# Hybrid state-space, gated linear recurrence and MLP block, single core

A Trainium2 kernel in Tile, and a series of changes to it. Each change is traced through the code, then its result is given.

The kernel normalises the input, runs the projections, a chunked state-space scan and a gated linear recurrence, merges both branches and applies a gated MLP. Most products are split into high and low F32R parts and take three matmuls each, accumulated in PSUM. The large output products go through `seven`, which queues seven block products as events on numbered steps; `run` then emits each step's loads, splits, sums and products. Operands rotate through pools of fixed size (`ar` 22, `ar0` 8, `wq` 5, `br` 6, `pb` 8, and two each of `raw`, `whi` and `wlo`), and `pin` adds an issue order to some instructions. Most other ordering follows from the tracked reads and writes of each tile, DRAM tiles included, from the waits for slots, and from the order in which the code first writes the tiles of one tag.

## The inputs

The reference program's inputs, by name, type and shape:

~~~text
x: float32 [1, 1024, 1024]
norm1_w: float32 [1, 1024]
w_in: float32 [1, 1024, 9760]
b_branch_gate: float32 [1, 2048]
ssm_conv_w: float32 [1, 4, 3072]
ssm_conv_b: float32 [1, 3072]
ssm_dt_bias: float32 [1, 32]
ssm_a_log: float32 [1, 32]
ssm_d: float32 [1, 32]
ssm_norm_w: float32 [1, 2048]
w_out_ssm: float32 [1, 2048, 1024]
lru_conv_w: float32 [1, 4, 1280]
lru_conv_b: float32 [1, 1280]
lru_w_r: float32 [1, 10, 128, 128]
lru_b_r: float32 [1, 1280]
lru_w_i: float32 [1, 10, 128, 128]
lru_b_i: float32 [1, 1280]
lru_lambda: float32 [1, 1280]
w_out_lru: float32 [1, 1280, 1024]
w_out: float32 [1, 1024, 1024]
norm2_w: float32 [1, 1024]
w_ffn_in: float32 [1, 1024, 5632]
w_ffn_out: float32 [1, 2816, 1024]
norm_f_w: float32 [1024]
~~~

## The kernel

This version passes the check below. Parts that the changes do not touch are left out, as marked.

~~~python
from contextlib import ExitStack
import concourse.bass as bass
import concourse.tile as tile
from concourse import mybir
from concourse.masks import make_identity
from concourse._compat import with_exitstack
F32 = mybir.dt.float32
F32R = mybir.dt.float32r
AF = mybir.ActivationFunctionType
ALU = mybir.AluOpType
PSUM = bass.MemoryType.PSUM
DRAM = bass.MemoryType.DRAM
P = 128
D = 1024
T = 1024
H = T // 2
KD = D // P
NH = 32
NG = 4
HPG = NH // NG
HD = 64
NCH = T // P
DIN = 2048
NLRU = 10
LRUW = NLRU * P
FF = 2816
NFF = FF // P
EPS = 1e-6
C_GATE = 0
C_Z = 2048
C_X = 4096
C_B = 6144
C_C = 6656
C_DT = 7168
C_LX = 7200
C_LG = 8480
PJ_GATE = 0
PJ_Z = 16
PJ_X = 32
PJ_B = 48
PJ_C = 52
PJ_LX = 56
PJ_LG = 66
PARAM_SIZES = dict(
    n1=8, gb=16, cw=24 * 4, cb=24, dsk=16, snw=16, lcw=10 * 4, lcb=10, lbr=10, lbi=10, lam=10, n2=8, nf=8,
)
PARAM_OFF = {}
# ... lines 48 to 51 left out
NPARAM = _o
WARM = 12
NUNIT = 22
NPART = 2
NLAST = NFF - 8 * NPART
@with_exitstack
def hybrid_block(ctx, tc, xT, w_in, w_dt, w_os, w_ol, w_o, w_fi, w_fo, w_fl, lru_w, params, heads, out):
    nc = tc.nc
    V, S, G, PE = nc.vector, nc.scalar, nc.gpsimd, nc.tensor
    const = ctx.enter_context(tc.tile_pool(name="const", bufs=1))
    wpool = ctx.enter_context(tc.tile_pool(name="wpool", bufs=2, reuse_waits="tile"))
    dram = ctx.enter_context(tc.tile_pool(name="dram", bufs=1, space=DRAM))
    def load(dst, src):
        return nc.sync.dma_start(out=dst, in_=src)
    def store(dst, src):
        nc.sync.dma_start(out=dst, in_=src)
    pinned = {}
    def pin(ins):
        e = ins.ins.engine
        if e in pinned:
            tc.add_manual_dep(
                ins.ins,
                pinned[e],
                mybir.DependencyInfo(mybir.DependencyClass.NoSync, mybir.DependencyReason.DATA),
                reason="order",
            )
        pinned[e] = ins.ins.name
    def split(hi, lo, src):
        ins = S.copy(hi, src)
        V.tensor_tensor(lo, src, hi.bitcast(F32), op=ALU.subtract)
        return ins
    def split_scaled(hi, lo, src, col):
        S.activation(hi, src, AF.Copy, scale=col)
        V.scalar_tensor_tensor(lo, src, col, hi.bitcast(F32), op0=ALU.mult, op1=ALU.subtract)
    raw_gates = 4
    last_gates = 4
# ... lines 88 to 90 left out
    def x_tiles(g, b):
        return [PJ_X + g * 4 + b * 2 + j for j in range(2)]
    def z_tiles(g, b):
        return [PJ_Z + g * 4 + b * 2 + j for j in range(2)]
# ... lines 95 to 97 left out
    for g in range(NG):
        n = 2 if g < 2 else 1
        fills[g, 0] = x_tiles(g, 1) + z_tiles(g, 0) + [PJ_GATE + gate_next + i for i in range(n)]
        gate_next += n
        if g < NG - 1:
            fills[g, 1] = [PJ_B + g + 1, PJ_C + g + 1] + x_tiles(g + 1, 0) + z_tiles(g, 1)
        else:
            fills[g, 1] = z_tiles(g, 1) + [PJ_GATE + i for i in range(gate_next, 16 - last_gates)]
        order += fills[g, 0] + fills[g, 1]
    for j in range(NLRU):
        order += [PJ_LX + j, PJ_LG + j]
    order += [PJ_GATE + i for i in range(16 - last_gates, 16)]
    wseq = [(w_in[f], KD) for f in order]
    wseq_in = len(wseq)
    wo_order = [list(range(KD)), [4, 0, 5, 1, 6, 2, 7, 3]]
    wseq += [(w_o[d], KD) for h in range(2) for d in wo_order[h]]
    wseq_out = len(wseq)
    wready = []
    wnext = [0]
    wstop = [wseq_in]
    def prefetch_w(parts=1):
# ... lines 119 to 122 left out
        raw = wpool.tile([P, kt, P], F32, name="raw", tag="raw", bufs=2)
        hi = wpool.tile([P, kt, P], F32R, name="whi", tag="whi")
        lo = wpool.tile([P, kt, P], F32R, name="wlo", tag="wlo")
# ... lines 126 to 130 left out
    def next_w(n=1):
        i = wnext[0]
        wnext[0] = i + 1
        while len(wready) < min(i + 1 + n, wstop[0]):
            prefetch_w()
        w = wready[i]
        wready[i] = None
        return w
    def mm3(ps, wts, xs, ks=None):
        n = len(xs)
        for i in ks if ks is not None else range(n):
            wh, wl = wts(i)
            xh, xl = xs[i]
            PE.matmul(ps, wh, xh, start=i == 0, stop=False)
            PE.matmul(ps, wl, xh, start=False, stop=False)
            PE.matmul(ps, wh, xl, start=False, stop=i == n - 1)
    def rms_scale(dst, sq, ps, scale, eps):
        ps = ps[:, : sq.shape[-1]]
        PE.matmul(ps, ones, sq, start=True, stop=True)
        S.activation(dst, ps, AF.Sqrt, bias=eps, scale=scale)
        V.reciprocal(dst, dst)
    def rms_scale_soon(dst, parts, ps, scale, eps):
# ... lines 153 to 162 left out
        r = const.tile([P, 4], F32, name="rms", tag="rms", bufs=4)[:, :nb]
# ... lines 164 to 171 left out
    def unit(pool, dt_=F32R, name="un"):
        return pool.tile([P, 2, H], dt_, name=name, tag="un")
    def act_pair(pool, src):
        u = unit(pool)
        hi, lo = u[:, 0, :], u[:, 1, :]
        split(hi, lo, src)
        return hi, lo
    def temp(name="tm", dt_=F32):
        return tp.tile([P, H], dt_, name=name, tag="tm")
    def load_half(src, name="ld"):
        t_ = temp(name)
        load(t_, src)
        return t_
    par = const.tile([P, NPARAM], F32, name="par")
    load(par, params)
    prefetch_w(2)
    def pcol(name, i=0):
        o = PARAM_OFF[name] + i
        return par[:, o : o + 1]
    def psl(name):
        return par[:, PARAM_OFF[name] : PARAM_OFF[name] + PARAM_SIZES[name]]
    ident = const.tile([P, P], F32, name="ident")
    make_identity(nc, ident)
    ones = const.tile([P, P], F32, name="ones")
    V.memset(ones, 1.0)
    epst = const.tile([P, 2], F32, name="epst")
    V.memset(epst[:, 0:1], EPS)
    V.memset(epst[:, 1:2], 4.0 * EPS)
    tri = const.tile([P, P], F32, name="tri")
    G.memset(tri, 1.0)
    G.affine_select(out=tri, in_=tri, pattern=[[1, P]], compare_op=ALU.is_ge, fill=0.0, base=0, channel_multiplier=-1)
    ustr = const.tile([P, P], F32, name="ustr")
    G.memset(ustr, 1.0)
    G.affine_select(out=ustr, in_=ustr, pattern=[[-1, P]], compare_op=ALU.is_gt, fill=0.0, base=0, channel_multiplier=1)
    with tc.tile_pool(name="warm", bufs=1, space=PSUM) as wp_:
        wps = wp_.tile([P, P], F32, name="wps")
        for _ in range(WARM):
            PE.matmul(wps, ones, ones, start=True, stop=True)
    half = const.tile([P, 16 + 96 + 24 + 20], F32, name="half")
# ... lines 211 to 217 left out
    hb = const.tile([P, 2, NH], F32, name="hb")
    anat = const.tile([P, NH], F32, name="anat")
    lsp = const.tile([P, NLRU], F32, name="lsp")
    cc = const.tile([P, NLRU], F32, name="cc")
    ncc = const.tile([P, NLRU], F32, name="ncc")
    cs_d = dram.tile([2, P, P], F32, name="cs_d")
    ecs_d = dram.tile([2, P, P], F32, name="ecs_d")
    gate_d = [dram.tile([P, T], F32, name=f"gate_d{i}") for i in range(16)]
    yn_d = [dram.tile([P, T], F32, name=f"yn_d{i}") for i in range(16)]
    yl_d = [dram.tile([P, T], F32, name=f"yl_d{i}") for i in range(NLRU)]
    res_d = [dram.tile([P, T], F32, name=f"res_d{i}") for i in range(KD)]
    ty_d = [dram.tile([P, T], F32, name=f"ty_d{i}") for i in range(16)]
    tl_d = [dram.tile([P, T], F32, name=f"tl_d{i}") for i in range(8)]
    t_d = [dram.tile([P, T], F32, name=f"t_d{i}") for i in range(8 * NPART)]
    act_d = [dram.tile([P, T], F32, name=f"act_d{i}") for i in range(NFF)]
    def row(t_):
        return t_.rearrange("p a b -> p (a b)")
    def t_store(pool, src, dst, k, swap=False):
        u1, u2 = unit(pool, F32, "tu"), unit(pool, F32, "tu")
        for u, i in ((u1, k), (u2, k + 4)):
# ... lines 238 to 251 left out
    with ExitStack() as st1:
        cst = st1.enter_context(tc.tile_pool(name="cst", bufs=1, reuse_waits="tile", side="right"))
        dt = cst.tile([P, NCH, NH], F32, name="dt")
        cs = cst.tile([P, NCH, NH], F32, name="cs")
        dec = cst.tile([P, NCH, NH], F32, name="dec")
        etot = cst.tile([P, NCH, NH], F32, name="etot")
        hnp = st1.enter_context(tc.tile_pool(name="hnp", bufs=1, reuse_waits="tile", side="right"))
        pp = st1.enter_context(tc.tile_pool(name="pp", bufs=2, space=PSUM))
        hn = [
            [(hnp.tile([P, H], F32R, name=f"hnh{h}{k}"), hnp.tile([P, H], F32R, name=f"hnl{h}{k}")) for k in range(KD)]
            for h in range(2)
        ]
        def proj_tile():
            return pp.tile([P, T], F32, name="pj", tag="pj")
        st_dt = ExitStack()
        dtf = st_dt.enter_context(tc.tile_pool(name="dtp", bufs=1, reuse_waits="tile")).tile([P, T], F32, name="dtf")
        with tc.tile_pool(name="n1p", bufs=1, reuse_waits="tile") as n1p:
            xr = [[n1p.tile([P, H], F32, name=f"xr{h}{k}") for k in range(KD)] for h in range(2)]
            xw = [
                [
                    (n1p.tile([P, H], F32R, name=f"xh{h}{k}"), n1p.tile([P, H], F32R, name=f"xl{h}{k}"))
# ... lines 273 to 276 left out
            rs1 = [n1p.tile([P, H], F32, name=f"rs1{h}") for h in range(2)]
# ... lines 278 to 283 left out
            def parts(h, k):
# ... lines 285 to 292 left out
                else:
                    sq = n1p.tile([P, H], F32, name="sq1", bufs=3)
                    S.activation(sq, x, AF.Square)
                    G.tensor_tensor(rs1[h], rs1[h], sq, op=ALU.add)
            def raw_gate(ps, w, h):
                mm3(ps[:, hcol[h]], lambda k: (w[0][:, k, :], w[1][:, k, :]), xw[h])
            def raw_gate_out(i, ps, h):
                gt = n1p.tile([P, H], F32, name="sq1", bufs=3)
                V.tensor_tensor(gt, ps[:, hcol[h]], rs1[h], op=ALU.mult)
                S.activation(gt, gt, AF.Tanh, bias=hgb[:, i : i + 1], scale=0.5)
                store(gate_d[i][:, hcol[h]], gt)
            def normalise(h, ks):
                for k in ks:
                    V.scalar_tensor_tensor(xr[h][k], xr[h][k], pcol("n1", k), rs1[h], op0=ALU.mult, op1=ALU.mult)
                    S.copy(hn[h][k][0], xr[h][k])
                    (V if k % 2 else G).tensor_tensor(
                        hn[h][k][1], xr[h][k], hn[h][k][0].bitcast(F32), op=ALU.subtract
                    )
            def scale(h):
                rms_scale_soon(rs1[h], [rs1[h]], sp1.tile([P, H], F32, name="nps"), 1.0 / D, epst[:, 0:1])
            with tc.tile_pool(name="sps1", bufs=2, space=PSUM) as sp1:
                pss = [proj_tile(), proj_tile(), sp1.tile([P, T], F32, name="pj2", bufs=1)]
# ... lines 315 to 338 left out
            stack = const.tile([P, NH], F32, name="stack")
# ... lines 340 to 342 left out
            wdt = n1p.tile([P, KD, NH], F32, name="wdt")
            load(wdt, w_dt)
            ps = proj_tile()
            for h in range(2):
# ... lines 347 to 349 left out
                S.copy(dtf[:, hcol[h]], ps[:, hcol[h]])
        def project(done):
            wh, wl = next_w()
            ps = proj_tile()
            for h in range(2):
                for q in range(2):
# ... lines 356 to 363 left out
                    yield
        def project_now(done):
            for _ in project(done):
                pass
        load(hb, heads.rearrange("a h -> (a h)").partition_broadcast(P).rearrange("p (a h) -> p a h", a=2))
        flat = lambda t_: t_.rearrange("p c h -> p (c h)")
        with tc.tile_pool(name="spp", bufs=1, reuse_waits="tile") as spp, tc.tile_pool(
            name="spps", bufs=1, space=PSUM
        ) as spps:
            def softplus(dst, x, n, nm):
                e = spp.tile([P, n], F32, name=f"spe{nm}")
                z = spp.tile([P, n], F32, name=f"spz{nm}")
                w = spp.tile([P, n], F32, name=f"spw{nm}")
# ... lines 377 to 388 left out
            def dt_parts():
                pin(S.activation(anat, hb[:, 1, :], AF.Exp))
                dps = spps.tile([P, NCH, NH], F32, name="p0")
                for c in range(NCH):
                    PE.matmul(dps[:, c, :], dtf[:, c * P : (c + 1) * P], stack, start=True, stop=True)
                dtx = spp.tile([P, NCH, NH], F32, name="dtx")
                V.tensor_tensor(dtx, dps, hb[:, 0:1, :].to_broadcast([P, NCH, NH]), op=ALU.add)
                softplus(flat(dt), flat(dtx), NCH * NH, "d")
                dA = spp.tile([P, NCH, NH], F32, name="dA")
# ... lines 398 to 401 left out
                csT = spp.tile([P, 2, P], F32, name="csT")
                ecsT = spp.tile([P, 2, P], F32, name="ecsT")
                p4 = spps.tile([P, 2, P], F32, name="p0")
# ... lines 405 to 410 left out
                p1 = spps.tile([P, 256], F32, name="p1")
                PE.matmul(p1, tri, dAf, start=True, stop=True)
                S.copy(flat(cs), p1)
                p2 = spps.tile([P, 256], F32, name="p2")
                PE.matmul(p2, ustr, dAf, start=True, stop=True)
                S.activation(flat(dec), p2, AF.Exp)
                p3 = spps.tile([P, 256], F32, name="p1")
# ... lines 418 to 420 left out
            nlam = spp.tile([P, NLRU], F32, name="nlam")
# ... lines 422 to 425 left out
        st_dt.close()
        def conv(dst, ps, taps, bias):
            S.activation(dst, ps, AF.Identity, bias=bias, scale=taps[3])
            for s in (1, 2, 3):
                pin(
                    V.scalar_tensor_tensor(
                        dst[:, s:], ps[:, : T - s], taps[3 - s], dst[:, s:], op0=ALU.mult, op1=ALU.add
                    )
                )
        with ExitStack() as ssm:
            sp = ssm.enter_context(tc.tile_pool(name="ssm", bufs=2, reuse_waits="tile"))
            sps = ssm.enter_context(tc.tile_pool(name="sps", bufs=1, space=PSUM))
            def conv_silu(dst, ps, ch):
                conv(dst, ps, [hcw[:, ch * 4 + j : ch * 4 + j + 1] for j in range(4)], hcb[:, ch : ch + 1])
                th = sp.tile([P, T], F32, name="th", bufs=1)
                S.activation(th, dst, AF.Tanh)
                V.scalar_tensor_tensor(dst, th, 1.0, dst, op0=ALU.add, op1=ALU.mult)
            xs, zs, bc = {}, {}, {}
            def x_done(f):
                i = f - PJ_X
                k = (i // 4, i % 4 // 2)
                def done(ps):
                    if i % 2 == 0:
                        xs[k] = sp.tile([P, 2, T], F32, name="xs", bufs=4)
                    conv_silu(xs[k][:, i % 2, :], ps, i)
                return done
            def z_done(f):
                i = f - PJ_Z
                def done(ps):
                    z = zs[i] = sp.tile([P, T], F32, name="zs", bufs=3)
                    S.activation(z, ps, AF.Tanh, scale=0.5)
                    V.scalar_tensor_tensor(z, z, 1.0, ps, op0=ALU.add, op1=ALU.mult)
                return done
            def gate_done(f):
                i = f - PJ_GATE
                def done(ps):
                    gt = sp.tile([P, T], F32, name="gt", bufs=1)
                    S.activation(gt, ps, AF.Tanh, bias=hgb[:, i : i + 1], scale=0.5)
                    store(gate_d[i], gt)
                return done
            def b_done(f):
                g = f - PJ_B
                def done(ps):
                    Bf = sp.tile([P, T], F32, name="Bf", bufs=1)
                    conv_silu(Bf, ps, 16 + g)
                    bc[g] = [Bf, None]
                return done
            def transpose_b(g):
                Bt = [sp.tile([P, NCH, P], F32R, name=n, bufs=1) for n in ("Bth", "Btl")]
                bc[g][1] = Bt
                for q in range(2):
                    bps = sps.tile([P, 4, P], F32, name="tr")
                    for c in range(4):
                        PE.transpose(bps[:, c, :], bc[g][0][:, (q * 4 + c) * P : (q * 4 + c + 1) * P], ident)
                    split(Bt[0][:, q * 4 : q * 4 + 4, :], Bt[1][:, q * 4 : q * 4 + 4, :], bps)
            def c_done(f):
                g = f - PJ_C
                def done(ps):
                    Bf = bc[g][0]
                    Cf = sp.tile([P, T], F32, name="Cf")
                    conv_silu(Cf, ps, 20 + g)
                    CBm = sp.tile([P, NCH, P], F32, name="CBm")
                    for q in range(2):
                        cps = sps.tile([P, 4, P], F32, name="tr")
# ... lines 490 to 497 left out
            def fill_of(f):
                for base, d in ((PJ_C, c_done), (PJ_B, b_done), (PJ_X, x_done), (PJ_Z, z_done), (PJ_GATE, gate_done)):
                    if f >= base:
                        yield from project(d(f))
                        return
            def fill_all(fs):
                for f in fs:
                    yield from fill_of(f)
            def wide(t_, g, b, c, n):
                h0 = g * HPG + b * 4
                return t_[:, c, h0 : h0 + 4].unsqueeze(2).to_broadcast([P, 4, n])
            def fetch(g, b, c):
                h0 = (c % 4) * NH + g * HPG + b * 4
                csb = sp.tile([P, 4, P], F32, name="csb")
                load(csb, cs_d[c // 4, h0 : h0 + 4].unsqueeze(0).to_broadcast([P, 4, P]))
                ecsb = None
                if c > 0:
                    ecsb = sp.tile([P, 2, P], F32, name="ecsb", bufs=3)
# ... lines 516 to 521 left out
            def ahead(g, b, c, csb):
# ... lines 523 to 525 left out
                E = sp.tile([P, 4, P], F32, name="E", bufs=2)
# ... lines 527 to 532 left out
                xps = sps.tile([P, 2, P], F32, name="tr")
                for j in range(2):
                    PE.transpose(xps[:, j, :], x[:, j, cs_], ident)
                xdt = sp.tile([P, 4, HD], F32, name="xdt", bufs=2)
# ... lines 537 to 540 left out
                if c < NCH - 1:
                    full = sp.tile([P, 4, HD], F32, name="xdd", bufs=1)
                    xdd = [sp.tile([P, 4, HD], F32R, name=n) for n in ("xddh", "xddl")]
# ... lines 544 to 547 left out
            def chunk(g, b, c, St, xdt, xdd, E, ecsb):
# ... lines 549 to 551 left out
                yb = sps.tile([P, 2, 2, P], F32, name="yb", bufs=2)
# ... lines 553 to 556 left out
                if c < NCH - 1:
                    spt = sps.tile([P, 4, HD], F32, name="st")
                    mm3(spt, lambda k: (Bt[0][:, c, :], Bt[1][:, c, :]), [xdd])
                    Sn = sp.tile([P, 4, HD], F32, name="Sn")
# ... lines 561 to 583 left out
                if c > 0:
                    t1 = sp.tile([P, 2, P], F32, name="t1")
# ... lines 586 to 589 left out
            def gate_and_norm(g, b):
# ... lines 591 to 598 left out
                if b == 0:
                    accs[g] = sp.tile([P, T], F32, name="acc", bufs=1)
                acc = accs[g]
                for c in hcol:
# ... lines 603 to 609 left out
                    nps = sps.tile([P, H], F32, name="st")
# ... lines 611 to 659 left out
        sp1 = ctx.enter_context(tc.tile_pool(name="sp1", bufs=5, reuse_waits="tile"))
        ar0 = ctx.enter_context(tc.tile_pool(name="ar0", bufs=8, reuse_waits="tile"))
        with tc.tile_pool(name="lru", bufs=1, reuse_waits="tile", side="right") as lp, tc.tile_pool(
            name="lps", bufs=2, space=PSUM
        ) as lps:
            u_, gl_ = {}, {}
            def lx_done(j):
                def done(ps):
                    u = lp.tile([P, T], F32, name="u", bufs=2)
                    conv(u, ps, [pcol("lcw", j * 4 + i) for i in range(4)], pcol("lcb", j))
                    uh = lp.tile([P, T], F32R, name="uh")
                    ul = lp.tile([P, T], F32R, name="ul")
                    split(uh, ul, u)
                    u_[j] = u, uh, ul
                return done
            def lg_done(j):
                def done(ps):
                    gl = lp.tile([P, T], F32, name="gl")
                    S.activation(gl, ps, AF.Gelu_apprx_tanh)
                    gl_[j] = gl
                return done
            def lru_gates(j):
                u, uh, ul = u_.pop(j)
                raw = lp.tile([P, 2, P], F32, name="lraw", bufs=2)
                load(raw, lru_w[:, j])
                gw = lp.tile([P, 2, P], F32R, name="lwh", bufs=2)
                gl = lp.tile([P, 2, P], F32R, name="lwl", bufs=2)
                split(gw, gl, raw)
                th = []
                for q, bname in ((0, hbr), (1, hbi)):
                    gp = lps.tile([P, T], F32, name="gp", tag="gp")
                    for c in hcol:
                        mm3(gp[:, c], lambda k: (gw[:, q, :], gl[:, q, :]), [(uh[:, c], ul[:, c])])
                    t_ = lp.tile([P, T], F32, name=f"lth{q}", bufs=2 - q)
                    S.activation(t_, gp, AF.Tanh, bias=bname[:, j : j + 1], scale=0.5)
                    th.append(t_)
                a = lp.tile([P, T], F32, name="a", bufs=2)
                S.activation(a, th[0], AF.Exp, bias=cc[:, j : j + 1], scale=cc[:, j : j + 1])
                S.activation(th[0], th[0], AF.Tanh, bias=ncc[:, j : j + 1], scale=ncc[:, j : j + 1])
                a2 = lp.tile([P, T], F32, name="a2")
# ... lines 700 to 720 left out
            def gate_done(i):
                def done(ps):
                    gt = lp.tile([P, T], F32, name="gl")
                    S.activation(gt, ps, AF.Tanh, bias=hgb[:, i : i + 1], scale=0.5)
                    S.dma_start(out=gate_d[i], in_=gt)
                return done
            for i in range(16 - last_gates, 16):
                project_now(gate_done(i))
    pb = ctx.enter_context(tc.tile_pool(name="pb", bufs=8, space=PSUM, reuse_waits="tile"))
    ar = ctx.enter_context(tc.tile_pool(name="ar", bufs=NUNIT, reuse_waits="tile"))
    br = ctx.enter_context(tc.tile_pool(name="br", bufs=6, reuse_waits="tile", side="right"))
    wq = ctx.enter_context(tc.tile_pool(name="wq", bufs=5, reuse_waits="tile", side="right"))
    keep = ctx.enter_context(tc.tile_pool(name="keep", bufs=1, reuse_waits="tile", side="right"))
    def bank():
        return pb.tile([P, H], F32, name="pbk", tag="pbk")
    def mm_act(ps, w, xs):
        mm3(ps, lambda k: (w[0][:, k, :], w[1][:, k, :]), xs)
    def temp2(name):
        return sp1.tile([P, H], F32, name=name, tag="ws1")
    def sumsq(acc, src, first):
        if first:
            S.activation(acc, src, AF.Square)
        else:
            sq = temp2("sq2")
            S.activation(sq, src, AF.Square)
            G.tensor_tensor(acc, acc, sq, op=ALU.add)
    blk = lambda t_: t_.rearrange("p (k c) -> p k c", c=P)
    def product(ps, w, xs, first, last):
        n = len(xs)
        for k in range(n):
            wh, wl = w[0][:, k, :], w[1][:, k, :]
            xh, xl = xs[k]
            PE.matmul(ps, wh, xh, start=first and k == 0, stop=False, skip_group_check=True)
            PE.matmul(ps, wl, xh, start=False, stop=False, skip_group_check=True)
            PE.matmul(ps, wh, xl, start=False, stop=last and k == n - 1, skip_group_check=True)
    N1, N2, N5, N3, N6, N7, N4 = range(7)
    CYC = 14
    events = {}
    def at(slot, f, *a):
        events.setdefault(slot, []).append((f, a))
    def run(slot):
        for f, a in events.pop(slot, ()):
            f(*a)
    def seven(c0_, act, tdf, w_of, out, pools=None, xpool=None, swap=False, done=None):
        pools = pools or {}
        wr, wop, xr_, xop, banks = {}, {}, {}, {}, {}
        def load_w(q, kh, g):
            if (q, kh) == (0, 0):
                t_ = wpool.tile([P, KD, P], F32, name="raw", tag="raw", bufs=2)
                t_ = t_.rearrange("p (a k) c -> p a k c", a=2)
            else:
                t_ = unit(pools.get((q, kh), ar), F32, "wr").rearrange("p a (k c) -> p a k c", c=P)
            for a in range(2):
                pin(load(t_[:, a], w_of(q * 4 + 2 * g + a, kh)))
            wr[q, kh, g] = t_
        def load_xop(n, kk):
            u = unit(xpool if xpool and n == N1 else ar, F32, "xr")
            src, o, h = {
                N2: (act, 4, 0), N5: (tdf, 0, 0), N3: (act, 4, 1), N1: (act, 0, 0),
                N6: (tdf, 4, 1), N7: (tdf, 0, 1), N4: (tdf, 4, 0),
            }[n]
            if swap and src is act:
                h = 1 - h
            for a in range(2):
                pin(load(u[:, a], src[o + 2 * kk + a][:, hcol[h]]))
            xr_[n, kk] = u
        def x_part(n, kk):
            hi, lo = (unit(xpool if xpool and n == N1 else ar, name=x) for x in ("xph", "xpl"))
            split(row(hi), row(lo), row(xr_.pop((n, kk))))
            xop.setdefault(n, []).extend((hi[:, a], lo[:, a]) for a in range(2))
        def w_sum(n, g):
            w = lambda q, kh: wr[q, kh, g]
            sub = lambda o, a, b: G.tensor_tensor(o, a, b, op=ALU.subtract)
            if n == 1:
                wr["s1", g] = unit(pools.get("s1", ar), F32, "ws").rearrange("p a (k c) -> p a k c", c=P)
                G.tensor_tensor(wr["s1", g], w(1, 0), w(1, 1), op=ALU.add)
            elif n == 2:
                sub(w(1, 0), w(0, 0), w(1, 0))
                sub(w(0, 0), wr["s1", g], w(0, 0))
            else:
                sub(w(0, 1), w(0, 1), w(0, 0))
        def w_part(n, g):
            key = {N2: (0, 1), N5: ("s1",), N3: (0, 1), N1: (0, 0), N6: (0, 0), N7: (1, 0), N4: (1, 1)}[n]
            hi, lo = (wpool.tile([P, 2, 4, P], F32R, name=x, tag=x) for x in ("whi", "wlo"))
            split(hi, lo, wr[(*key, g)])
            wop[n, g] = hi, lo
        def products(n, g):
            first, last = n in (N1, N2, N5), n in (N2, N3, N4)
            q, h = {N2: (0, 0), N5: (1, 1), N3: (0, 1), N1: (0, 0), N6: (0, 1), N7: (1, 1), N4: (1, 0)}[n]
            hi, lo = wop.pop((n, g))
            for a in range(2):
                p = 2 * g + a
                b = "x" if n == N2 else "v" if n in (N5, N3) else "u", p
                if first:
                    banks[b] = bank()
                product(banks[b], (hi[:, a], lo[:, a]), xop[n], first, last)
                d = q * 4 + p
                r, new = out(d, 1 - h if swap else h)
                if new and n in (N1, N5, N3, N4):
                    S.copy(r, banks[b])
                else:
                    V.tensor_tensor(r, r, banks[b], op=ALU.add)
                if done:
                    done(n, d)
        for g in range(2):
            at(c0_ - 4 + g, load_w, 0, 0, g)
            at(c0_ - 3 + g, load_w, 0, 1, g)
            at(c0_ - 2 + g, load_w, 1, 0, g)
            at(c0_ - 2 + g, load_w, 1, 1, g)
            for n in range(7):
                at(c0_ + 2 * n - 4 + g, load_xop, n, g)
                at(c0_ + 2 * n - 2 + g, x_part, n, g)
                at(c0_ + 2 * n + g - 1, w_part, n, g)
                at(c0_ + 2 * n + g, products, n, g)
            for n in range(1, 4):
                at(c0_ + n + g, w_sum, n, g)
        rank = {f: r for r, f in enumerate((load_xop, load_w, w_part, x_part, w_sum, products))}
        for s in events:
            events[s].sort(key=lambda e: rank.get(e[0], 0 if e[0] not in later else 9))
    later = set()
    res = []
    def out_res(i):
        def out(d, h):
            while len(res) < KD:
                res.append(unit(br if len(res) < 6 else wq, F32, "res"))
            return res[d][:, h, :], i == 0
        return out
    def load_gate(i):
        gt = unit(wq, F32, "gt")
        load(row(gt), gate_d[i])
        return gt
    def gate_res(d):
        gt = load_gate(d)
        V.scalar_tensor_tensor(row(res[d]), row(gt), 1.0, row(res[d]), op0=ALU.add, op1=ALU.mult)
    yo = []
    dw, dx = [], []
    def direct_load(i):
        t_ = wpool.tile([P, KD, P], F32, name="raw", tag="raw", bufs=2)
        for a in range(4):
            load(t_[:, 2 * a : 2 * a + 2], w_ol[i * 4 + a, :, 8:10])
        hi, lo = (wpool.tile([P, KD, P], F32R, name=x, tag=x) for x in ("whi", "wlo"))
        split(hi, lo, t_)
        dw.append((hi, lo))
    def direct_x(i):
        u = unit(ar0, F32, "dx")
        load(row(u), yl_d[8 + i])
        hi, lo = unit(ar0, name="dxh"), unit(ar0, name="dxl")
        split(row(hi), row(lo), row(u))
        dx.append((hi, lo))
    def direct(i):
        for a in range(4):
            yo.append(unit(ar0, F32, "yo"))
            for h in range(2):
                ps = bank()
                w = dw[i]
                product(
                    ps,
                    (w[0][:, 2 * a : 2 * a + 2], w[1][:, 2 * a : 2 * a + 2]),
                    [(x[0][:, h], x[1][:, h]) for x in dx],
                    True,
                    True,
                )
                S.copy(yo[-1][:, h, :], ps)
    mg = [[None] * KD for _ in range(2)]
    def merge(d, h):
        gt = temp2("gt")
        load(gt, gate_d[8 + d][:, hcol[h]])
        r, y = res[d][:, h, :], yo[d][:, h, :]
        V.scalar_tensor_tensor(y, gt, 1.0, y, op0=ALU.add, op1=ALU.mult)
        G.tensor_tensor(r, r, y, op=ALU.add)
        mg[h][d] = act_pair(ar, r)
    def merged(n, d):
        if n in (N2, N6, N7, N4):
            merge(d, int(n in (N2, N4)))
    DIR = 2 * CYC
    for i in range(2):
        seven(
            i * CYC,
            yn_d[8 * i : 8 * i + 8],
            ty_d[8 * i : 8 * i + 8],
            lambda d, kh, i=i: w_os[d, i, :, kh * 4 : kh * 4 + 4],
            out_res(i),
            xpool=ar0 if i == 0 else None,
        )
    seven(
        DIR + 4,
        yl_d[:8],
        tl_d,
        lambda d, kh: w_ol[d, :, kh * 4 : kh * 4 + 4],
        lambda d, h: (yo[d][:, h, :], False),
        swap=True,
        done=merged,
    )
    later |= {direct, gate_res}
    for i in range(2):
        at(DIR - 2 + i, direct_load, i)
        at(DIR - 2 + i, direct_x, i)
        at(DIR + 2 * i, direct, i)
    for d in range(KD):
        at(DIR + d, gate_res, d)
    for s in sorted(events):
        run(s)
    events.clear()
    pinned.clear()
    order = pin
    raws, wops = {}, {}
    def pair_load(n):
        raws[n] = []
        for q in range(2):
            raw = wpool.tile([P, KD, P], F32, name="raw", tag="raw", bufs=2)
            load(raw, w_fi[q * NFF + n])
            raws[n].append(raw)
    def pair_a1(n):
        hi = wpool.tile([P, KD, P], F32R, name="whi", tag="whi")
        lo = wpool.tile([P, KD, P], F32R, name="wlo", tag="wlo")
        order(split(hi, lo, raws[n][0]))
        wops[n] = {"a11": (hi[:, 0:4, :], lo[:, 0:4, :]), "a12": (hi[:, 4:8, :], lo[:, 4:8, :])}
    def pair_sums(n):
        g_, u_ = raws[n]
        s1 = sp1.tile([P, H], F32, name="ws1", tag="ws1")
        wops[n]["raw1"] = s1
        G.tensor_tensor(blk(s1), u_[:, 0:4, :], u_[:, 4:8, :], op=ALU.add)
        G.tensor_tensor(u_[:, 0:4, :], g_[:, 0:4, :], u_[:, 0:4, :], op=ALU.subtract)
        G.tensor_tensor(g_[:, 0:4, :], blk(s1), g_[:, 0:4, :], op=ALU.subtract)
        G.tensor_tensor(g_[:, 4:8, :], g_[:, 4:8, :], g_[:, 0:4, :], op=ALU.subtract)
    def pair_s1(n):
        hi, lo = (sp1.tile([P, H], F32R, name=x, tag="ws1") for x in ("ws1h", "ws1l"))
        order(split(hi, lo, wops[n].pop("raw1")))
        wops[n]["s1"] = blk(hi), blk(lo)
    def pair_s(n, q):
        hi, lo = unit(wq, name="wsh"), unit(wq, name="wsl")
        order(split(row(hi), row(lo), raws[n][q].rearrange("p k c -> p (k c)")))
        for i, name in enumerate((("s2", "s4"), ("s3", "a22"))[q]):
            wops[n][name] = blk(hi[:, i, :]), blk(lo[:, i, :])
    def t_parts(x, k, u1, u2, pool):
        V.tensor_tensor(u1[:, 0, :], u1[:, 1, :], u1[:, 0, :], op=ALU.subtract)
        V.tensor_tensor(u1[:, 1, :], u2[:, 1, :], u1[:, 1, :], op=ALU.subtract)
        V.tensor_tensor(u2[:, 1, :], u2[:, 1, :], u1[:, 0, :], op=ALU.subtract)
        V.tensor_tensor(u2[:, 0, :], u2[:, 0, :], u2[:, 1, :], op=ALU.subtract)
        for u, names in ((u1, ("t1", "t3")), (u2, ("t4", "t2"))):
            hi, lo = unit(pool, name="xth"), unit(pool, name="xtl")
            split(row(hi), row(lo), row(u))
            for i, name in enumerate(names):
                x[name][k] = hi[:, i, :], lo[:, i, :]
    wstop[0] = wseq_out
    rs2u = keep.tile([P, 2, H], F32, name="rs2")
# ... lines 967 to 969 left out
    for h in range(2):
        for i, d in enumerate(wo_order[h]):
# ... lines 972 to 992 left out
            elif d >= 4:
                x2["b22"][k] = act_pair(ar, b)
            else:
                t_parts(x2, k, bn[k], bn[k + 4], ar)
            if h == 1 and i == 0:
                rms_scale(rs2[0], rs2[0], bank(), 1.0 / D, epst[:, 0:1])
    pair_s(0, 0)
    def finish_pair(j, c0, c1):
        V.tensor_tensor(row(c0), row(c0), row(rs2u), op=ALU.mult)
        order(S.activation(row(c0), row(c0), AF.Silu))
        V.tensor_tensor(c1[:, 1, :], c1[:, 1, :], rs2[1], op=ALU.mult)
        V.tensor_tensor(row(c0), row(c0), row(c1), op=ALU.mult)
        store(act_d[j], row(c0))
    def first_pair():
        wo, x = wops[0], x2
        c0, c1 = unit(br, F32, "c0"), unit(br, F32, "c1")
        pu, px, pv, pw = bank(), bank(), bank(), bank()
        pair_load(1)
        product(pu, wo["a11"], x["b11"], True, False)
        product(px, wo["a12"], x["b21"], True, True)
        product(pv, wo["s4"], x["b22"], True, True)
        S.copy(c0[:, 0, :], pu)
        S.copy(c0[:, 1, :], pv)
        pair_s(0, 1)
        product(pw, wo["s1"], x["t1"], True, True)
        S.copy(c1[:, 1, :], pw)
        product(pu, wo["s2"], x["t2"], False, True)
        V.tensor_tensor(c0[:, 0, :], c0[:, 0, :], px, op=ALU.add)
        py = bank()
        product(py, wo["s3"], x["t3"], True, True)
        V.tensor_tensor(c0[:, 1, :], c0[:, 1, :], pw, op=ALU.add)
        pair_a1(1)
        pair_sums(1)
        rms_scale(rs2[1], rs2[1], bank(), 1.0 / D, epst[:, 0:1])
        V.tensor_tensor(c0[:, 1, :], c0[:, 1, :], pu, op=ALU.add)
        S.copy(c1[:, 0, :], py)
        V.tensor_tensor(c1[:, 1, :], c1[:, 1, :], py, op=ALU.add)
        pair_s1(1)
        pz = bank()
        product(pz, wo["a22"], x["t4"], True, True)
        V.tensor_tensor(c1[:, 1, :], c1[:, 1, :], pu, op=ALU.add)
        V.tensor_tensor(c1[:, 0, :], c1[:, 0, :], pu, op=ALU.add)
        V.tensor_tensor(c1[:, 0, :], c1[:, 0, :], pz, op=ALU.add)
        V.tensor_tensor(c1[:, 0, :], c1[:, 0, :], rs2[0], op=ALU.mult)
        pair_s(1, 0)
        pair_s(1, 1)
        finish_pair(0, c0, c1)
    def pair(n, nxt, pump):
        wo, x = wops.pop(n), x2
        raws.pop(n)
        c0, c1 = unit(br, F32, "c0"), unit(br, F32, "c1")
        prep = (lambda f, *a: f(nxt, *a)) if nxt is not None else (lambda f, *a: None)
        prep(pair_load)
        pu, pv, px = bank(), bank(), bank()
        product(pu, wo["a11"], x["b11"], True, False)
        order(S.copy(c0[:, 0, :], pu))
        pump()
        product(pv, wo["s1"], x["t1"], True, False)
        order(S.copy(c1[:, 1, :], pv))
        pump()
        product(pu, wo["s2"], x["t2"], False, False)
        order(S.copy(c0[:, 1, :], pu))
        prep(pair_a1)
        pump()
        product(px, wo["a12"], x["b21"], True, True)
        prep(pair_sums)
        V.tensor_tensor(c0[:, 0, :], c0[:, 0, :], px, op=ALU.add)
        pump()
        product(pu, wo["s3"], x["t3"], False, False)
        prep(pair_s1)
        V.tensor_tensor(c1[:, 1, :], c1[:, 1, :], pu, op=ALU.add)
        pump()
        product(pv, wo["s4"], x["b22"], False, True)
        V.tensor_tensor(c0[:, 1, :], c0[:, 1, :], pv, op=ALU.add)
        prep(pair_s, 0)
        pump()
        product(pu, wo["a22"], x["t4"], False, True)
        V.tensor_tensor(c1[:, 0, :], pu, rs2[0], op=ALU.mult)
        prep(pair_s, 1)
        pump()
        finish_pair(n, c0, c1)
    res = [None] * KD
    def load_res(d):
        res[d] = unit(br if d < 6 else wq, F32, "res2")
        pin(load(row(res[d]), res_d[d]))
    for i in range(NPART):
        seven(
            i * CYC,
            act_d[8 * i : 8 * i + 8],
            t_d[8 * i : 8 * i + 8],
            lambda d, kh, i=i: w_fo[d, :, i * 8 + kh * 4 : i * 8 + kh * 4 + 4],
            lambda d, h: (res[d][:, h, :], False),
            pools={"s1": wq, **({(1, 0): ar0} if i == 0 else {k: ar0 for k in ((0, 1), (1, 0), (1, 1))})},
        )
    for d in range(KD):
        at(-2 + d // 4 * 3, load_res, d)
    todo = []
    def pump():
        while todo:
            try:
                return next(todo[0])
            except StopIteration:
                todo.pop(0)
    def lead():
        for s in range(-4, 0):
            run(s)
            yield
    first_pair()
    for j in range(1, NFF):
        k = j - 6
        if 0 <= k < 8 * NPART and k % 8 < 4:
            todo.append(t_store(ar, act_d, t_d, k))
        if j == NFF - 1:
            todo.append(lead())
        pair(j, None if j == NFF - 1 else j + 1, pump)
    while todo:
        pump()
    wl, act = [], [[], []]
    def last_w(n):
        for i in range(len(wl), n):
            raw = sp1.tile([P, H], F32, name="wl", tag="ws1")
            load(raw, w_fl[i])
            wl.append(act_pair(ar, raw))
    def last_act(h, k):
        raw = sp1.tile([P, H], F32, name="al", tag="ws1")
        load(raw, act_d[8 * NPART + k][:, hcol[h]])
        act[h].append(act_pair(ar0 if h == 0 or k < 2 else ar, raw))
# ... lines 1120 to 1127 left out
    def w_last(d):
        def wts(k):
            b = d * nk + k
            c = slice(b % 4 * P, (b % 4 + 1) * P)
            return wl[b // 4][0][:, c], wl[b // 4][1][:, c]
        return wts
# ... lines 1134 to 1175 left out
def _tiles(w, cols):
    import numpy as np
    k = w.shape[0] // P
    return np.stack([w[:, c : c + P].reshape(k, P, P).transpose(1, 0, 2) for c in cols])
def _cols(v):
    return v.reshape(-1, P).T
# ... lines 1182 to 1228 left out
def build(arrays):
    import concourse.bacc as _bacc
    nc = _bacc.Bacc("TRN2", target_bir_lowering=False, num_devices=1)
    args = {
        k: nc.dram_tensor(f"in_{k}", v.shape, mybir.dt.from_np(v.dtype), kind="ExternalInput").ap()
        for k, v in arrays.items()
    }
    out = nc.dram_tensor("out_0", (KD, P, T), F32, kind="ExternalOutput").ap()
    with tile.TileContext(nc) as tc:
        hybrid_block(tc, out=out, **args)
    return nc
def kernel(**inputs):
    import numpy as np
    from concourse.bass_utils import run_bass_kernel_spmd as _run
    arrays = {k: np.ascontiguousarray(v) for k, v in _layout(inputs).items()}
    nc = build(arrays)
    r = _run(nc, [{f"in_{k}": v for k, v in arrays.items()}], core_ids=[0])
    o = r.results[0]["out_0"]
    return np.ascontiguousarray(o.reshape(D, T).T).reshape(1, T, D)
~~~

## The check

Each version is built for the chip and then run in the instruction-level simulator with its race detector on. The run must end, and the outputs must be finite and agree with the reference within bounds. A version can fail by a data race (a PSUM bank conflict among them), a semaphore race, a deadlock, NaN or inf, wrong values, a read of memory that it has not written, or a refusal by the build. The simulator fills memory that was never written with NaN and refuses most reads of bytes that still belong to an earlier tile. Tile gives a tile its slot at its first write; tiles of one tag take their slots in the order in which the code first writes them, while other ready work may be reordered; a deadlock over slots is found when the kernel is built.

## Change 1, to the kernel above

~~~diff
--- before.py
+++ after.py
@@ -761,7 +761,7 @@
     def run(slot):
         for f, a in events.pop(slot, ()):
             f(*a)
-    def seven(c0_, act, tdf, w_of, out, pools=None, xpool=None, swap=False, done=None):
+    def seven(c0_, act, tdf, w_of, out, pools=None, xpool=None, swap=False, done=None, more=None):
         pools = pools or {}
         wr, wop, xr_, xop, banks = {}, {}, {}, {}, {}
         def load_w(q, kh, g):
@@ -813,10 +813,12 @@
                 b = "x" if n == N2 else "v" if n in (N5, N3) else "u", p
                 if first:
                     banks[b] = bank()
-                product(banks[b], (hi[:, a], lo[:, a]), xop[n], first, last)
                 d = q * 4 + p
+                product(banks[b], (hi[:, a], lo[:, a]), xop[n], first, last and more is None)
+                if last and more:
+                    product(banks[b], *more(d, 1 - h if swap else h), False, True)
                 r, new = out(d, 1 - h if swap else h)
-                if new and n in (N1, N5, N3, N4):
+                if n in new:
                     S.copy(r, banks[b])
                 else:
                     V.tensor_tensor(r, r, banks[b], op=ALU.add)
@@ -842,23 +844,21 @@
     def out_res(i):
         def out(d, h):
             while len(res) < KD:
-                res.append(unit(br if len(res) < 6 else wq, F32, "res"))
-            return res[d][:, h, :], i == 0
+                res.append(unit(br if len(res) < 6 else ar, F32, "res"))
+            return res[d][:, h, :], (N1, N5, N3, N4) if i == 0 else ()
         return out
-    def load_gate(i):
-        gt = unit(wq, F32, "gt")
-        load(row(gt), gate_d[i])
-        return gt
     def gate_res(d):
-        gt = load_gate(d)
-        V.scalar_tensor_tensor(row(res[d]), row(gt), 1.0, row(res[d]), op0=ALU.add, op1=ALU.mult)
+        for h in range(2):
+            gt = temp2("gt")
+            load(gt, gate_d[d][:, hcol[h]])
+            V.scalar_tensor_tensor(res[d][:, h], gt, 1.0, res[d][:, h], op0=ALU.add, op1=ALU.mult)
     yo = []
     dw, dx = [], []
     def direct_load(i):
         t_ = wpool.tile([P, KD, P], F32, name="raw", tag="raw", bufs=2)
         for a in range(4):
             load(t_[:, 2 * a : 2 * a + 2], w_ol[i * 4 + a, :, 8:10])
-        hi, lo = (wpool.tile([P, KD, P], F32R, name=x, tag=x) for x in ("whi", "wlo"))
+        hi, lo = (unit(wq, name=x).rearrange("p a (k c) -> p (a k) c", c=P) for x in ("dwh", "dwl"))
         split(hi, lo, t_)
         dw.append((hi, lo))
     def direct_x(i):
@@ -867,20 +867,18 @@
         hi, lo = unit(ar0, name="dxh"), unit(ar0, name="dxl")
         split(row(hi), row(lo), row(u))
         dx.append((hi, lo))
-    def direct(i):
-        for a in range(4):
+    def two(d, h):
+        w, a = dw[d // 4], d % 4
+        return (w[0][:, 2 * a : 2 * a + 2], w[1][:, 2 * a : 2 * a + 2]), [(x[0][:, h], x[1][:, h]) for x in dx]
+    def out_yo(d, h):
+        while len(yo) <= d:
             yo.append(unit(ar0, F32, "yo"))
-            for h in range(2):
-                ps = bank()
-                w = dw[i]
-                product(
-                    ps,
-                    (w[0][:, 2 * a : 2 * a + 2], w[1][:, 2 * a : 2 * a + 2]),
-                    [(x[0][:, h], x[1][:, h]) for x in dx],
-                    True,
-                    True,
-                )
-                S.copy(yo[-1][:, h, :], ps)
+        return yo[d][:, h, :], (N1, N3, N4)
+    def direct():
+        for d in range(4, KD):
+            ps = bank()
+            product(ps, *two(d, 0), True, True)
+            S.copy(out_yo(d, 0)[0], ps)
     mg = [[None] * KD for _ in range(2)]
     def merge(d, h):
         gt = temp2("gt")
@@ -903,21 +901,22 @@
             xpool=ar0 if i == 0 else None,
         )
     seven(
-        DIR + 4,
+        DIR + 1,
         yl_d[:8],
         tl_d,
         lambda d, kh: w_ol[d, :, kh * 4 : kh * 4 + 4],
-        lambda d, h: (yo[d][:, h, :], False),
+        out_yo,
         swap=True,
         done=merged,
+        more=two,
     )
     later |= {direct, gate_res}
     for i in range(2):
         at(DIR - 2 + i, direct_load, i)
         at(DIR - 2 + i, direct_x, i)
-        at(DIR + 2 * i, direct, i)
+    at(DIR, direct)
     for d in range(KD):
-        at(DIR + d, gate_res, d)
+        at(DIR + 1 + d // 2, gate_res, d)
     for s in sorted(events):
         run(s)
     events.clear()
@@ -1081,7 +1080,7 @@
             act_d[8 * i : 8 * i + 8],
             t_d[8 * i : 8 * i + 8],
             lambda d, kh, i=i: w_fo[d, :, i * 8 + kh * 4 : i * 8 + kh * 4 + 4],
-            lambda d, h: (res[d][:, h, :], False),
+            lambda d, h: (res[d][:, h, :], ()),
             pools={"s1": wq, **({(1, 0): ar0} if i == 0 else {k: ar0 for k in ((0, 1), (1, 0), (1, 1))})},
         )
     for d in range(KD):
~~~

The change folds the two-tile product of `dw` and `dx` into the closing products of the third `seven` call, starts that call three slots earlier, and moves the `dw`, gate and last two `res` tiles to other pools. Two things are to be checked: whether `ar0` can give every `yo` tile a slot while `dx` is still to be read, and whether `ar` has room for two `res` tiles.

`ar0` has 8 slots. `direct_x` leaves four `dx` tiles there, read until the `two` products of N4. `direct` first writes `yo[4]` to `yo[7]`, which fills it, and the N1 copies need four more for `yo[0]` to `yo[3]`. N6, N7 and N4 accumulate into the "u" banks those copies must read first, so `dx` is never freed: one circle. `ar` holds the two `res` tiles: its peak in the third call, at `x_part` in step `c0_ + 3`, is 8 operands, 3 `xr`, 7 weights, 2 `mg` and 2 `res`, which is 22, equal to `NUNIT`.

A circle in `wpool` is met earlier. With `c0_` 29, `load_w(0, 0, g)` takes both `raw` slots in steps 25 and 26, and `direct_load`, appended after them in step 26, waits. They are freed by `w_part` of N6, steps 36 and 37. `w_part` of N1 fills both `whi` slots, which only the N1 products free. Those open `pbk` banks behind the four of `direct`, which reads `dw[1]`, still unloaded. No `yo` tile is written by then; the build stops at `raw`.

Verdict: it deadlocks.

Result: the version deadlocked.

~~~text
DeadlockException: Deadlock detected!
Tile raw_9609 (needed by I-9610, InstDMACopy from kernel.py::65) is waiting for a slot of tag 'raw' (without tag= or offset=, a tile's tag is its name) of pool 'wpool' (bufs=2); all of that tag's slots are held by raw_9567, raw_9606.
Tile whi_9792 (needed by I-9794, InstTensorCopy from kernel.py::80) is waiting for a slot of tag 'whi' (without tag= or offset=, a tile's tag is its name) of pool 'wpool' (bufs=2); all of that tag's slots are held by whi_9690, whi_9741.
Tile gt_10224 (needed by I-10225, InstDMACopy from kernel.py::65) is waiting for a slot of tag 'ws1' of pool 'sp1' (bufs=5); all of that tag's slots are held by gt_10204, gt_9877, gt_9904, gt_9957, gt_9984.
If the tiles on a line above must be live at the same time, raise bufs= for their tag or give some of them another tag.
[cut]
~~~

## Change 2, to the kernel above

~~~diff
--- before.py
+++ after.py
@@ -62,7 +62,7 @@
     wpool = ctx.enter_context(tc.tile_pool(name="wpool", bufs=2, reuse_waits="tile"))
     dram = ctx.enter_context(tc.tile_pool(name="dram", bufs=1, space=DRAM))
     def load(dst, src):
-        return nc.sync.dma_start(out=dst, in_=src)
+        nc.sync.dma_start(out=dst, in_=src)
     def store(dst, src):
         nc.sync.dma_start(out=dst, in_=src)
     pinned = {}
@@ -84,7 +84,7 @@
         S.activation(hi, src, AF.Copy, scale=col)
         V.scalar_tensor_tensor(lo, src, col, hi.bitcast(F32), op0=ALU.mult, op1=ALU.subtract)
     raw_gates = 4
-    last_gates = 4
+    last_gates = 2
     early = 6
     late = 2
     order = [PJ_GATE + i for i in range(raw_gates)]
@@ -771,7 +771,7 @@
             else:
                 t_ = unit(pools.get((q, kh), ar), F32, "wr").rearrange("p a (k c) -> p a k c", c=P)
             for a in range(2):
-                pin(load(t_[:, a], w_of(q * 4 + 2 * g + a, kh)))
+                load(t_[:, a], w_of(q * 4 + 2 * g + a, kh))
             wr[q, kh, g] = t_
         def load_xop(n, kk):
             u = unit(xpool if xpool and n == N1 else ar, F32, "xr")
@@ -782,7 +782,7 @@
             if swap and src is act:
                 h = 1 - h
             for a in range(2):
-                pin(load(u[:, a], src[o + 2 * kk + a][:, hcol[h]]))
+                load(u[:, a], src[o + 2 * kk + a][:, hcol[h]])
             xr_[n, kk] = u
         def x_part(n, kk):
             hi, lo = (unit(xpool if xpool and n == N1 else ar, name=x) for x in ("xph", "xpl"))
@@ -834,7 +834,7 @@
                 at(c0_ + 2 * n + g, products, n, g)
             for n in range(1, 4):
                 at(c0_ + n + g, w_sum, n, g)
-        rank = {f: r for r, f in enumerate((load_xop, load_w, w_part, x_part, w_sum, products))}
+        rank = {f: r for r, f in enumerate((load_w, load_xop, w_part, x_part, w_sum, products))}
         for s in events:
             events[s].sort(key=lambda e: rank.get(e[0], 0 if e[0] not in later else 9))
     later = set()
@@ -1074,7 +1074,7 @@
     res = [None] * KD
     def load_res(d):
         res[d] = unit(br if d < 6 else wq, F32, "res2")
-        pin(load(row(res[d]), res_d[d]))
+        load(row(res[d]), res_d[d])
     for i in range(NPART):
         seven(
             i * CYC,
@@ -1085,7 +1085,8 @@
             pools={"s1": wq, **({(1, 0): ar0} if i == 0 else {k: ar0 for k in ((0, 1), (1, 0), (1, 1))})},
         )
     for d in range(KD):
-        at(-2 + d // 4 * 3, load_res, d)
+        at(-1 + d // 4, load_res, d)
+        events[-1 + d // 4].insert(0, events[-1 + d // 4].pop())
     todo = []
     def pump():
         while todo:
~~~

The change unpins the loads in `seven` and `load_res`, issues `load_w` ahead of `load_xop`, moves the `load_res` calls to other slots, and lowers `last_gates` to two. Two things are to be checked: whether the new order of first writes in `ar` lets every waiting tile get a slot, and whether `br` and `wq` can hold the `res` tiles beside the last pair's tiles.

`ar` has 22 slots. `load_w` and `load_xop` only take slots, so swapping them leaves the count after both unchanged. In the third call the peak in code order comes at `x_part` in step `c0_ + 3`: 8 operand tiles, 3 `xr`, 7 weights, 2 `mg`, which is 20. In the last calls `seven` itself needs at most 11 plus 4 weights. The steps of `lead` may wait for `x2` tiles, but the products of pair 21 that free those read none of `lead`'s tiles. Unpinning removes only `NoSync` edges; data edges remain.

`br` has 6 slots. Pair 21 first writes `c0` and `c1` before the second `pump`; step -1 runs no earlier than the fourth. Pair 20's two leave with its `finish_pair`, so `res` 0 to 3 make six. `res` 4 and 5, in step 0, follow pair 21's code and inherit its `c0` and `c1`; N5 first uses them in step 4. In `wq`, pair 21's four tiles are freed by its products; two `res` and two `s1` then need 4 of 5. Every `last_gates` bound moves together.

Verdict: it passes the check.

Result: the version passed the check.

## Change 3, to the kernel above

~~~diff
--- before.py
+++ after.py
@@ -761,7 +761,7 @@
     def run(slot):
         for f, a in events.pop(slot, ()):
             f(*a)
-    def seven(c0_, act, tdf, w_of, out, pools=None, xpool=None, swap=False, done=None):
+    def seven(c0_, act, tdf, w_of, out, pools=None, xpool=None, swap=False, done=None, more=None):
         pools = pools or {}
         wr, wop, xr_, xop, banks = {}, {}, {}, {}, {}
         def load_w(q, kh, g):
@@ -813,10 +813,12 @@
                 b = "x" if n == N2 else "v" if n in (N5, N3) else "u", p
                 if first:
                     banks[b] = bank()
-                product(banks[b], (hi[:, a], lo[:, a]), xop[n], first, last)
                 d = q * 4 + p
+                product(banks[b], (hi[:, a], lo[:, a]), xop[n], first, last and more is None)
+                if last and more:
+                    product(banks[b], *more(d, 1 - h if swap else h), False, True)
                 r, new = out(d, 1 - h if swap else h)
-                if new and n in (N1, N5, N3, N4):
+                if n in new:
                     S.copy(r, banks[b])
                 else:
                     V.tensor_tensor(r, r, banks[b], op=ALU.add)
@@ -842,16 +844,14 @@
     def out_res(i):
         def out(d, h):
             while len(res) < KD:
-                res.append(unit(br if len(res) < 6 else wq, F32, "res"))
-            return res[d][:, h, :], i == 0
+                res.append(unit(br if len(res) < 6 else ar, F32, "res"))
+            return res[d][:, h, :], (N1, N5, N3, N4) if i == 0 else ()
         return out
-    def load_gate(i):
-        gt = unit(wq, F32, "gt")
-        load(row(gt), gate_d[i])
-        return gt
     def gate_res(d):
-        gt = load_gate(d)
-        V.scalar_tensor_tensor(row(res[d]), row(gt), 1.0, row(res[d]), op0=ALU.add, op1=ALU.mult)
+        for h in range(2):
+            gt = temp2("gt")
+            load(gt, gate_d[d][:, hcol[h]])
+            V.scalar_tensor_tensor(res[d][:, h], gt, 1.0, res[d][:, h], op0=ALU.add, op1=ALU.mult)
     yo = []
     dw, dx = [], []
     def direct_load(i):
@@ -867,20 +867,18 @@
         hi, lo = unit(ar0, name="dxh"), unit(ar0, name="dxl")
         split(row(hi), row(lo), row(u))
         dx.append((hi, lo))
-    def direct(i):
-        for a in range(4):
+    def two(d, h):
+        w, a = dw[d // 4], d % 4
+        return (w[0][:, 2 * a : 2 * a + 2], w[1][:, 2 * a : 2 * a + 2]), [(x[0][:, h], x[1][:, h]) for x in dx]
+    def out_yo(d, h):
+        while len(yo) <= d:
             yo.append(unit(ar0, F32, "yo"))
-            for h in range(2):
-                ps = bank()
-                w = dw[i]
-                product(
-                    ps,
-                    (w[0][:, 2 * a : 2 * a + 2], w[1][:, 2 * a : 2 * a + 2]),
-                    [(x[0][:, h], x[1][:, h]) for x in dx],
-                    True,
-                    True,
-                )
-                S.copy(yo[-1][:, h, :], ps)
+        return yo[d][:, h, :], (N1, N3, N4)
+    def direct():
+        for d in range(4, KD):
+            ps = bank()
+            product(ps, *two(d, 0), True, True)
+            S.copy(out_yo(d, 0)[0], ps)
     mg = [[None] * KD for _ in range(2)]
     def merge(d, h):
         gt = temp2("gt")
@@ -903,21 +901,22 @@
             xpool=ar0 if i == 0 else None,
         )
     seven(
-        DIR + 4,
+        DIR + 1,
         yl_d[:8],
         tl_d,
         lambda d, kh: w_ol[d, :, kh * 4 : kh * 4 + 4],
-        lambda d, h: (yo[d][:, h, :], False),
+        out_yo,
         swap=True,
         done=merged,
+        more=two,
     )
     later |= {direct, gate_res}
     for i in range(2):
         at(DIR - 2 + i, direct_load, i)
         at(DIR - 2 + i, direct_x, i)
-        at(DIR + 2 * i, direct, i)
+    at(DIR, direct)
     for d in range(KD):
-        at(DIR + d, gate_res, d)
+        at(DIR + 1 + d // 2, gate_res, d)
     for s in sorted(events):
         run(s)
     events.clear()
@@ -1081,7 +1080,7 @@
             act_d[8 * i : 8 * i + 8],
             t_d[8 * i : 8 * i + 8],
             lambda d, kh, i=i: w_fo[d, :, i * 8 + kh * 4 : i * 8 + kh * 4 + 4],
-            lambda d, h: (res[d][:, h, :], False),
+            lambda d, h: (res[d][:, h, :], ()),
             pools={"s1": wq, **({(1, 0): ar0} if i == 0 else {k: ar0 for k in ((0, 1), (1, 0), (1, 1))})},
         )
     for d in range(KD):
~~~

The change folds the two-tile product of `dw` and `dx` into the closing products of the third `seven` call, begins that call three slots earlier, and leaves `dw` in `wpool`. Two things are to be checked: whether `w_part` can get its `whi` and `wlo` slots while `dw` is still to be read, and whether `ar0` can hold the `yo` tiles together with `dx`.

`whi` and `wlo` have two slots each. `direct_load` first writes its pair in steps 26 and 27, `w_part` of N1 in steps 28 and 29, and a tag's first writes keep code order. So every `w_part` of the third call stands behind `split(hi, lo, t_)`, which reads the `raw` tile of `direct_load`.

That `raw` tile has no slot. With `c0_` 29, `load_w(0, 0, 0)` and `load_w(0, 0, 1)` take both in steps 25 and 26, and `direct_load(0)` is appended after them in step 26. The two are freed by `w_part` of N6, steps 36 and 37, which needs a `whi` behind those of `dw`. `raw` waits for `w_part`, `w_part` for `dw`, `dw` for `raw`: closed.

Two more circles lie behind it. A filled `dw` would keep both `whi` slots until the `two` products of N3 and N4, which need `w_part` themselves. In `ar0`, four `dx` and `yo[4]` to `yo[7]` fill 8 slots, while N1 must copy into `yo[0]` before N4 can read `dx` last. Neither is reached, since `dw` and `yo` are never written.

Verdict: it deadlocks.

Result: the version deadlocked.

~~~text
DeadlockException: Deadlock detected!
Tile raw_9609 (needed by I-9610, InstDMACopy from kernel.py::65) is waiting for a slot of tag 'raw' (without tag= or offset=, a tile's tag is its name) of pool 'wpool' (bufs=2); all of that tag's slots are held by raw_9567, raw_9606.
Tile gt_10224 (needed by I-10225, InstDMACopy from kernel.py::65) is waiting for a slot of tag 'ws1' of pool 'sp1' (bufs=5); all of that tag's slots are held by gt_10204, gt_9877, gt_9904, gt_9957, gt_9984.
If the tiles on a line above must be live at the same time, raise bufs= for their tag or give some of them another tag.
  line 1243, in kernel: nc = build(arrays)
  line 1236, in build: with tile.TileContext(nc) as tc:
~~~

## Change 4, on top of change 2

~~~diff
--- before.py
+++ after.py
@@ -842,23 +842,21 @@
     def out_res(i):
         def out(d, h):
             while len(res) < KD:
-                res.append(unit(br if len(res) < 6 else wq, F32, "res"))
-            return res[d][:, h, :], i == 0
+                res.append(unit(br if len(res) < 6 else ar, F32, "res"))
+            return res[d][:, h, :], (N1, N5, N3, N4) if i == 0 else ()
         return out
-    def load_gate(i):
-        gt = unit(wq, F32, "gt")
-        load(row(gt), gate_d[i])
-        return gt
     def gate_res(d):
-        gt = load_gate(d)
-        V.scalar_tensor_tensor(row(res[d]), row(gt), 1.0, row(res[d]), op0=ALU.add, op1=ALU.mult)
+        for h in range(2):
+            gt = temp2("gt")
+            load(gt, gate_d[d][:, hcol[h]])
+            V.scalar_tensor_tensor(res[d][:, h], gt, 1.0, res[d][:, h], op0=ALU.add, op1=ALU.mult)
     yo = []
     dw, dx = [], []
     def direct_load(i):
         t_ = wpool.tile([P, KD, P], F32, name="raw", tag="raw", bufs=2)
         for a in range(4):
             load(t_[:, 2 * a : 2 * a + 2], w_ol[i * 4 + a, :, 8:10])
-        hi, lo = (wpool.tile([P, KD, P], F32R, name=x, tag=x) for x in ("whi", "wlo"))
+        hi, lo = (unit(wq, name=x).rearrange("p a (k c) -> p (a k) c", c=P) for x in ("dwh", "dwl"))
         split(hi, lo, t_)
         dw.append((hi, lo))
     def direct_x(i):
@@ -1014,26 +1012,20 @@
         S.copy(c0[:, 0, :], pu)
         S.copy(c0[:, 1, :], pv)
         pair_s(0, 1)
+        V.tensor_tensor(c0[:, 0, :], c0[:, 0, :], px, op=ALU.add)
         product(pw, wo["s1"], x["t1"], True, True)
         S.copy(c1[:, 1, :], pw)
-        product(pu, wo["s2"], x["t2"], False, True)
-        V.tensor_tensor(c0[:, 0, :], c0[:, 0, :], px, op=ALU.add)
-        py = bank()
-        product(py, wo["s3"], x["t3"], True, True)
         V.tensor_tensor(c0[:, 1, :], c0[:, 1, :], pw, op=ALU.add)
+        product(pu, wo["s2"], x["t2"], False, False)
         pair_a1(1)
+        V.tensor_tensor(c0[:, 1, :], c0[:, 1, :], pu, op=ALU.add)
+        product(pu, wo["s3"], x["t3"], False, False)
+        rms_scale(rs2[1], rs2[1], bank(), 1.0 / D, epst[:, 0:1])
         pair_sums(1)
-        rms_scale(rs2[1], rs2[1], bank(), 1.0 / D, epst[:, 0:1])
-        V.tensor_tensor(c0[:, 1, :], c0[:, 1, :], pu, op=ALU.add)
-        S.copy(c1[:, 0, :], py)
-        V.tensor_tensor(c1[:, 1, :], c1[:, 1, :], py, op=ALU.add)
+        V.tensor_tensor(c1[:, 1, :], c1[:, 1, :], pu, op=ALU.add)
         pair_s1(1)
-        pz = bank()
-        product(pz, wo["a22"], x["t4"], True, True)
-        V.tensor_tensor(c1[:, 1, :], c1[:, 1, :], pu, op=ALU.add)
-        V.tensor_tensor(c1[:, 0, :], c1[:, 0, :], pu, op=ALU.add)
-        V.tensor_tensor(c1[:, 0, :], c1[:, 0, :], pz, op=ALU.add)
-        V.tensor_tensor(c1[:, 0, :], c1[:, 0, :], rs2[0], op=ALU.mult)
+        product(pu, wo["a22"], x["t4"], False, True)
+        V.tensor_tensor(c1[:, 0, :], pu, rs2[0], op=ALU.mult)
         pair_s(1, 0)
         pair_s(1, 1)
         finish_pair(0, c0, c1)
~~~

The change moves two `res` tiles to `ar`, the `dw` tiles to `wq` and the gates to half-width temporaries, and makes `first_pair` accumulate four products in `pu`. Two things are to be checked: whether `ar` has slots for those `res` tiles beside the operands and the `mg` pairs, and whether each read of `pu` in `first_pair` sees exactly the products its output needs.

`res[6]` and `res[7]` take two of `ar`'s 22 slots from the first N5 copies until the N4 merges. In the third call the code-order peak is at `x_part` in step `c0_ + 3`: 8 operand tiles, 3 `xr`, 7 weights, 2 `mg`, 2 `res`, which is 22. Step `c0_ + 11` again reaches 8 operands, 1 weight, 11 `mg` and 2 `res`, also 22, before that product frees four operands. No step of the third call passes 22, so there code order always finds a slot. The four `dw` tiles fit `wq`'s 5, and each half-width `gt` is released by the operation after its load. The tuple from `out_res` is true exactly for `i == 0`.

In `first_pair`, `pu` starts once, with `a11`, and later products pass `False` as `first`. `c0[:, 0, :]` copies it then; `c0[:, 1, :]` adds it after `s2`; `c1[:, 1, :]` after `s3`; `c1[:, 0, :]` scales it after `a22`. These are the same sums as in the version it starts from. Tracked accesses order each read before the next product, the Trainium skill's page "PSUM — Partial Sum Buffer" says that hardware allows a synchronised read in mid-group, and every matmul of `product` has `skip_group_check=True`.

Verdict: it passes the check.

Result: the version passed the check.

## Change 5, to the kernel above

~~~diff
--- before.py
+++ after.py
@@ -761,7 +761,7 @@
     def run(slot):
         for f, a in events.pop(slot, ()):
             f(*a)
-    def seven(c0_, act, tdf, w_of, out, pools=None, xpool=None, swap=False, done=None):
+    def seven(c0_, act, tdf, w_of, out, pools=None, xpool=None, swap=False, done=None, more=None):
         pools = pools or {}
         wr, wop, xr_, xop, banks = {}, {}, {}, {}, {}
         def load_w(q, kh, g):
@@ -858,7 +858,7 @@
         t_ = wpool.tile([P, KD, P], F32, name="raw", tag="raw", bufs=2)
         for a in range(4):
             load(t_[:, 2 * a : 2 * a + 2], w_ol[i * 4 + a, :, 8:10])
-        hi, lo = (wpool.tile([P, KD, P], F32R, name=x, tag=x) for x in ("whi", "wlo"))
+        hi, lo = (unit(wq, name=x).rearrange("p a (k c) -> p (a k) c", c=P) for x in ("dwh", "dwl"))
         split(hi, lo, t_)
         dw.append((hi, lo))
     def direct_x(i):
@@ -867,20 +867,18 @@
         hi, lo = unit(ar0, name="dxh"), unit(ar0, name="dxl")
         split(row(hi), row(lo), row(u))
         dx.append((hi, lo))
-    def direct(i):
-        for a in range(4):
+    def two(d, h):
+        w, a = dw[d // 4], d % 4
+        return (w[0][:, 2 * a : 2 * a + 2], w[1][:, 2 * a : 2 * a + 2]), [(x[0][:, h], x[1][:, h]) for x in dx]
+    def out_yo(d, h):
+        while len(yo) <= d:
             yo.append(unit(ar0, F32, "yo"))
-            for h in range(2):
-                ps = bank()
-                w = dw[i]
-                product(
-                    ps,
-                    (w[0][:, 2 * a : 2 * a + 2], w[1][:, 2 * a : 2 * a + 2]),
-                    [(x[0][:, h], x[1][:, h]) for x in dx],
-                    True,
-                    True,
-                )
-                S.copy(yo[-1][:, h, :], ps)
+        return yo[d][:, h, :], (N1, N3, N4)
+    def direct():
+        for d in range(4, KD):
+            ps = bank()
+            product(ps, *two(d, 0), True, True)
+            S.copy(out_yo(d, 0)[0], ps)
     mg = [[None] * KD for _ in range(2)]
     def merge(d, h):
         gt = temp2("gt")
@@ -903,21 +901,22 @@
             xpool=ar0 if i == 0 else None,
         )
     seven(
-        DIR + 4,
+        DIR + 1,
         yl_d[:8],
         tl_d,
         lambda d, kh: w_ol[d, :, kh * 4 : kh * 4 + 4],
-        lambda d, h: (yo[d][:, h, :], False),
+        out_yo,
         swap=True,
         done=merged,
+        more=two,
     )
     later |= {direct, gate_res}
     for i in range(2):
         at(DIR - 2 + i, direct_load, i)
         at(DIR - 2 + i, direct_x, i)
-        at(DIR + 2 * i, direct, i)
+    at(DIR, direct)
     for d in range(KD):
-        at(DIR + d, gate_res, d)
+        at(DIR + 1 + d // 2, gate_res, d)
     for s in sorted(events):
         run(s)
     events.clear()
@@ -1081,7 +1080,7 @@
             act_d[8 * i : 8 * i + 8],
             t_d[8 * i : 8 * i + 8],
             lambda d, kh, i=i: w_fo[d, :, i * 8 + kh * 4 : i * 8 + kh * 4 + 4],
-            lambda d, h: (res[d][:, h, :], False),
+            lambda d, h: (res[d][:, h, :], ()),
             pools={"s1": wq, **({(1, 0): ar0} if i == 0 else {k: ar0 for k in ((0, 1), (1, 0), (1, 1))})},
         )
     for d in range(KD):
~~~

The change gives `seven` a `more` parameter, reduces `direct` to one half of four `yo` tiles, starts the third `seven` call three slots earlier, and moves `dw` to `wq`. Two things are to be checked: whether every half of `yo` receives the terms of `two` exactly once, and whether the test on `new` in `products` copies only into halves that hold no earlier sum.

`seven` takes `more`, but `products` still calls `product(banks[b], (hi[:, a], lo[:, a]), xop[n], first, last)` and never uses it. Only `direct` calls `two`, for half 0 of `yo[4]` to `yo[7]`, so twelve of the sixteen halves get no such term. The test `if new and n in (N1, N5, N3, N4)` sees the tuple of `out_yo` as true, so N5 copies over the four halves that `direct` wrote. Both places give wrong values.

A slot circle ends the build before any value exists. With `c0_` 29, `load_w(0, 0, g)` takes both `raw` slots in steps 25 and 26; `direct_load(0)`, appended after them in step 26, waits for one, and `direct_load(1)` stands behind it. The two are freed by `w_part` of N6, steps 36 and 37. `w_part` of N1 fills both `whi` slots in steps 28 and 29, and N2 waits for them. The N1 products that free them first write their `pbk` banks behind the four of `direct` in step 28. `direct` reads `dw[1]`, which `direct_load(1)` has not loaded: closed.

Verdict: it deadlocks.

Result: the version deadlocked.

~~~text
DeadlockException: Deadlock detected!
Tile gt_10152 (needed by I-10153, InstDMACopy from kernel.py::65) is waiting for a slot of tag 'ws1' of pool 'sp1' (bufs=5); all of that tag's slots are held by gt_10132, gt_9859, gt_9880, gt_9921, gt_9942.
Tile raw_9609 (needed by I-9610, InstDMACopy from kernel.py::65) is waiting for a slot of tag 'raw' (without tag= or offset=, a tile's tag is its name) of pool 'wpool' (bufs=2); all of that tag's slots are held by raw_9567, raw_9606.
Tile whi_9786 (needed by I-9788, InstTensorCopy from kernel.py::80) is waiting for a slot of tag 'whi' (without tag= or offset=, a tile's tag is its name) of pool 'wpool' (bufs=2); all of that tag's slots are held by whi_9690, whi_9741.
If the tiles on a line above must be live at the same time, raise bufs= for their tag or give some of them another tag.
[cut]
~~~
